# A change to a kernel

A Trainium2 kernel in raw Bass. Each change is traced through the code before it is run; then its result is given, and at the end why.

## The inputs

From the reference program:

~~~python
D_MODEL = 1024
BATCH = 1
SEQ = 2048
DEPTH = 1
D_MIX = D_MODEL
NORM_EPS = 1e-6
GLA_HEADS = 4
GLA_DK = 64
GLA_DV = 128
GLA_KW = GLA_HEADS * GLA_DK
GLA_VW = GLA_HEADS * GLA_DV
GLA_GATE_RANK = 16
GLA_TAU = 16.0
GLA_CHUNK = 64
RWKV_HEAD = 64
RWKV_W = D_MIX - GLA_VW
RWKV_HEADS = RWKV_W // RWKV_HEAD
RWKV_DECAY_RANK = 64
RWKV_A_RANK = 64
RWKV_GN_EPS = 64e-5
GLA_SPLITS = (GLA_KW, GLA_KW, GLA_VW, GLA_GATE_RANK, GLA_VW)
RWKV_SHIFT_SPLITS = (RWKV_W, RWKV_W, RWKV_W, RWKV_DECAY_RANK, RWKV_A_RANK)
GLA_IN = sum(GLA_SPLITS)
RWKV_SHIFT_W = sum(RWKV_SHIFT_SPLITS)
RWKV_IN = RWKV_SHIFT_W + RWKV_W
IN_WIDTH = GLA_IN + RWKV_IN
GRID_W = 64
CTX_LEN = 256
N_MIXERS = 3
MIX_SHORTCONV = 0
MIX_HYENA = 1
MIX_ATTN = 2
CONV_W = 3
EPS = 1e-6
HY_ORDER = 2
HY_EMB = 33
HY_BANDS = (HY_EMB - 1) // 2
HY_FILTER_HIDDEN = 64
HY_FAST_DECAY = 0.3
HY_SLOW_DECAY = 1.5
HY_TARGET = 1e-2
HEAD_DIM = 128
N_Q_HEADS = D_MODEL // HEAD_DIM
N_KV_HEADS = 2
AXIS_DIM = HEAD_DIM // 2
def setup_inputs(seed=0):
    out = dict(first_inputs(seed))
    for name, value in second_inputs(seed + 1).items():
        if name != "x":
            out[name + "_2"] = value
    return out
def setup_inputs(seed=0):
    import zlib
    import numpy as np
    out = dict(_drawn_inputs(seed))
    spreads = {}
    factors = {'gla_gate_bias': 3.004,
     'rwkv_w_up': 3.572,
     'rwkv_a0': 3.399,
     'rwkv_k_k': 2.676,
     'rwkv_ln_w': 2.889,
     'rwkv_ln_b': 6.505,
     'ada_b_2': 3.568,
     'norm_g_2': 4.091}
    for name, (base, spread) in spreads.items():
        noise = np.random.default_rng([zlib.crc32(name.encode()), seed]).standard_normal(out[name].shape)
        drawn = base * np.exp(spread * noise) if base else spread * noise
        out[name] = jnp.asarray(drawn.astype(out[name].dtype))
    for name, factor in factors.items():
        out[name] = (out[name] * factor).astype(out[name].dtype)
    return out
~~~

## The kernel

This version passes the check below. Parts that the changes do not touch are left out, as marked.

~~~python
from contextlib import ExitStack
import numpy as np
import concourse.bass as bass
from concourse import mybir
F32 = mybir.dt.float32
U32 = mybir.dt.uint32
ALU = mybir.AluOpType
ACT = mybir.ActivationFunctionType
AX = mybir.AxisListType
P = 128
T = 2048
D = 1024
KD = D // P
TT = T // P
EARLY = 4
Q = 4
QT = T // Q
# ... lines 18 to 25 left out
NE, CAP = 16, 256
# ... lines 27 to 43 left out
        s = signal if signal is not None else self.chain
        self.n[s.num] = self.n.get(s.num, 0) + 1
        instruction.then_inc(s, 1)
        self.engine.wait_ge(s, self.n[s.num])
def semaphores(nc, ctx, names):
    return {name: ctx.enter_context(nc.semaphore(f"{ctx.name}_{name}")) for name in names}
def meet(nc, s):
    numbers = [x.num for x in s.values()]
    nc.all_engine_barrier(sems_to_clear=range(min(numbers), max(numbers) + 1))
class Phase(ExitStack):
    def __init__(self, name):
        super().__init__()
# ... lines 56 to 61 stand in the diff
def rwkv(nc, k, x, norm_w_col, c_col, w_in, w_up, a_up, cols, mu_lora_col, mT):
    HP, NT, NG = 4, 16, 32
    F32R = mybir.dt.float32r
    BF16 = mybir.dt.bfloat16
    wv = w_in.rearrange("(kb p) n -> p kb n", p=P)
    with Phase("rw") as ctx:
        s = semaphores(nc, ctx, [
            "small", "ones", "silu", "derived", "x0", "x1", "x2", "x3", "xsq", "xvar", "xsd", "rstd", "scaled", "scaled_a", "x_turned", "h", "h_hi", "h_lo_p", "h_lo_v",
            "hs0", "hs1", "hs2", "hs3", "w0", "w1", "w_hi", "w_lo", "job",
            "lraw", "lmix", "lora", "tw", "sw", "ta", "cs", "pcs", "exps", "r_exp", "raw", "mixed", "kk", "kk_sq", "ssq",
            "k_forms", "r_form", "rk", "n2_part", "n2", "tg", "gate", "bonus", "pre",
            "chain_v",
            "tr", "tr_kept", "sc", "sc_half", "sc_kept", "nil", "nt0", "nt", "t_turned", "corner", "corner_kept", "t", "nil_across", "nt_raw", "t_raw", "e", "e_kept", "dt",
            "x", "x_kept", "wu", "wu_kept", "gh", "q_part", "gh_kept", "state_mm", "state", "y_in", "y_first", "y", "y_kept",
            "centred", "ysq", "yvar", "ysd", "ynorm", "out", "stored"])
# ... lines 77 to 80 left out
        wraw = [sb(nc, ctx, f"w_loaded{i}", [P, KD, P]) for i in range(NRAW)]
# ... lines 82 to 84 left out
        par = sb(nc, ctx, "head_params", [P, HP, 12])
# ... lines 86 to 92 left out
        raws = [sb(nc, ctx, f"raw{i}", [P, QT]) for i in range(2)]
# ... lines 94 to 123 left out
        x_in, hs_out = [s[f"x{i}"] for i in range(4)], [s[f"hs{i}"] for i in range(4)]
        w_raw_in = (s["w0"], s["w1"])
# ... lines 126 to 131 left out
        job, before = {}, []
# ... lines 133 to 159 left out
        with nc.Block() as block:
            @block.tensor
            def _(pe):
# ... lines 163 to 181 left out
                def product(i, name, parts):
# ... lines 183 to 187 left out
                    hi, lo = w_hi[n % 3], w_lo[n % 3]
                    for part in parts:
# ... lines 190 to 192 left out
                        for kb in range(4 * part, 4 * part + 4):
                            nc.tensor.matmul(psum, lo[:, kb, :], h_hi[:, kb, :], start=(kb == 0), stop=False)
                            nc.tensor.matmul(psum, hi[:, kb, :], h_lo[:, kb, :], start=False, stop=False)
                            mm = nc.tensor.matmul(psum, hi[:, kb, :], h_hi[:, kb, :], start=False, stop=(kb == KD - 1))
# ... lines 197 to 441 left out
            def _(sp):
                for t in range(4):
                    sp.dma_start(xt[:, t, :], x[0, t * P:(t + 1) * P, :]).then_inc(x_in[t], 16)
# ... lines 445 to 449 left out
                sp.dma_start(par[:], cols.rearrange("h p c -> p h c")).then_inc(s["small"], 16)
# ... lines 451 to 464 left out
                def load_x(q):
                    sp.wait_ge(s["h_lo_p"], 4 * q)
                    sp.wait_ge(s["h_lo_v"], 4 * q)
                    for n in range(4):
                        sp.wait_ge(hs_out[n], 32 * q)
                        sp.dma_start(xt[:, n, :], x[0, (4 * q + n) * P:(4 * q + n + 1) * P, :]).then_inc(x_in[n], 16)
                def store(i):
                    sp.wait_ge(s["out"], i + 1)
                    sp.dma_start(mT[i % HP + 4][:, i // HP * QT:(i // HP + 1) * QT], ob[:]).then_inc(s["stored"], 16)
# ... lines 474 to 478 left out
                for g in slots:
                    i, half = tile_of(g)
                    for part in range(5):
                        if half == 0 and part == 0 and 0 <= i - 4 < NT:
                            store(i - 4)
# ... lines 484 to 490 left out
                sp.wait_ge(s["stored"], 16 * NT)
# ... lines 492 to 494 left out
            def _(act):
# ... lines 496 to 503 left out
                def square_x(t):
                    act.wait_ge(x_in[t % 4], t // 4 * 16 + 16)
# ... lines 506 to 523 left out
                def keep_block(i, name):
# ... lines 525 to 527 left out
                    if name == "lr":
                        if q:
                            act.wait_ge(s["stored"], 16 * (i - 3))
# ... lines 531 to 537 left out
                    else:
                        m = ("k", "r", "v").index(name)
                        n, mu = 3 * i + m, par[:, i % HP, (1, 0, 2)[m]:(1, 0, 2)[m] + 1]
# ... lines 541 to 543 left out
                        nc.scalar.activation(carry[:, (q + 1) % 2, i % HP, m:m + 1], psum[:, QT - 1:QT], ACT.Copy, scale=mu).then_inc(s["raw"], 1)
# ... lines 545 to 570 left out
                def keys(i):
# ... lines 572 to 575 left out
                    nc.scalar.activation(kk[:], kx[:], ACT.Copy, scale=par[:, i % HP, 5:6]).then_inc(s["kk"], 1)
                    nc.scalar.activation(sq[:], kx[:], ACT.Square, scale=par[:, i % HP, 5:6]).then_inc(s["kk_sq"], 1)
# ... lines 578 to 683 left out
            def _(dve):
# ... lines 685 to 696 left out
                def keep_lo(x):
# ... lines 698 to 700 left out
                    at = (slice(None), slice(4 * b, 4 * b + 4), slice(n % 4 * P, n % 4 * P + P))
                    nc.vector.tensor_tensor(h_lo[at], staged(x), h_hi[at].bitcast(F32), ALU.subtract).then_inc(s["h_lo_v"], 1)
# ... lines 703 to 711 left out
                def mix_raw(i, name, dst):
# ... lines 713 to 715 left out
                    dve.wait_ge(s["raw"], n + 1)
# ... lines 717 to 738 left out
                def bonus_terms(i):
                    go.settle()
                    dve.wait_ge(s["ssq"], i + 1)
                    go.put(nc.vector.scalar_tensor_tensor(rk[:], r[:], par[:, i % HP, 7:8], a[:], ALU.mult, ALU.mult), s["rk"])
# ... lines 743 to 780 left out
                def keep_final(i):
                    go.settle()
                    dve.wait_ge(s["job"], job[("y", i)] + 1)
                    wait_for(dve, s["stored"], i * 16)
                    go.put(nc.vector.scalar_tensor_tensor(ob[:], psum_of(("y", i)), par[:, i % HP, 8:9], bonus[i % 3][:], ALU.mult, ALU.add), s["pre"])
                def finish(i):
                    go.settle()
                    go.put(nc.vector.scalar_tensor_tensor(ob[:], ob[:], par[:, i % HP, 9:10], sg[i % 3][:], ALU.add, ALU.mult), s["out"])
# ... lines 789 to 897 left out
                go.put(nc.vector.tensor_scalar(drv[:, :, 0:2], par[:, :, 3:5], 0.5, None, ALU.mult))
                go.put(nc.vector.tensor_scalar(drv[:, :, 2:3], par[:, :, 6:7], 0.5, None, ALU.mult))
                go.put(nc.vector.tensor_scalar(drv[:, :, 3:4], par[:, :, 6:7], -0.5, 1.0, ALU.mult, ALU.add))
                go.put(nc.vector.tensor_scalar(drv[:, :, 4:5], par[:, :, 1:2], -1.0, 1.0, ALU.mult, ALU.add))
                go.put(nc.vector.tensor_scalar(drv[:, :, 5:6], par[:, :, 0:1], -1.0, 1.0, ALU.mult, ALU.add))
                go.put(nc.vector.tensor_scalar(drv[:, :, 6:7], par[:, :, 2:3], -1.0, 1.0, ALU.mult, ALU.add))
# ... lines 904 to 952 left out
            def _(pool):
# ... lines 954 to 959 left out
                def keep_lo(x):
                    n, b = x // 2, x % 2
                    pool.wait_ge(s["h_hi"], x // 8 * 8 + 4 * b + n % 4 + 1)
                    at = (slice(None), slice(4 * b, 4 * b + 4), slice(n % 4 * P, n % 4 * P + P))
                    nc.gpsimd.tensor_tensor(h_lo[at], staged(x), h_hi[at].bitcast(F32), ALU.subtract).then_inc(s["h_lo_p"], 1)
# ... lines 965 to 1027 left out
def gla(nc, k, w_in, gate_up, gate_bias_col, norm_col, mT, ada_w, ada_b):
    F32R = mybir.dt.float32r
    wv = w_in.rearrange("(kb p) n -> p kb n", p=P)
    NU, NB = 2 * Q, 6
    with Phase("gl") as ctx:
        s = semaphores(nc, ctx, [
            "wl", "par", "wl_hi", "wl_lo", "w0", "w1", "w_hi", "w_lo", "h0", "h1", "h_hi", "h_lo", "h_free", "job",
# ... lines 1035 to 1037 left out
        wraw = [sb(nc, ctx, f"w_loaded{i}", [P, KD, P]) for i in range(2)]
# ... lines 1039 to 1068 left out
        h_in, w_raw_in, ada_in, stored = (s["h0"], s["h1"]), (s["w0"], s["w1"]), (s["ada_w0"], s["ada_w1"]), (s["stored0"], s["stored1"])
        job, before = {}, []
        def halves_of(n):
            name = blocks[n % NB]
            if name[0] == "v":
                at = (slice(None), slice(None), slice(int(name[1]) * P, int(name[1]) * P + P))
                return v_hi[at], v_lo[at]
# ... lines 1076 to 1085 left out
        with nc.Block() as block:
            @block.tensor
            def _(pe):
# ... lines 1089 to 1098 left out
                def channel_product(u, name, hi, lo, rows, first, last):
                    psum = begin((name, u))
                    for kb in range(KD):
                        if first:
                            h_ready(u, kb)
                        nc.tensor.matmul(psum[0:rows, :], lo[:, kb, :], h_hi[:, kb, :], start=(kb == 0), stop=False)
                        nc.tensor.matmul(psum[0:rows, :], hi[:, kb, :], h_lo[:, kb, :], start=False, stop=False)
                        mm = nc.tensor.matmul(psum[0:rows, :], hi[:, kb, :], h_hi[:, kb, :], start=False, stop=(kb == KD - 1))
# ... lines 1107 to 1180 left out
                for u in range(NU):
# ... lines 1182 to 1184 left out
                    if u == 0:
                        pe.wait_ge(s["par"], 64)
# ... lines 1187 to 1212 left out
            def _(sp):
# ... lines 1214 to 1233 left out
                def store(c):
                    gp, q = divmod(c, Q)
                    for h in range(2):
                        sp.wait_ge(s["out"], 2 * c + h + 1)
                        sp.dma_start(mT[2 * gp + h][:, q * QT:(q + 1) * QT], ob[h][:]).then_inc(stored[h], 16)
                sp.dma_start(wl[:], wv[:, :, GLA_LR:GLA_LR + RANK]).then_inc(s["wl"], 16)
                load_h(0, 0)
                sp.dma_start(gup[:], gate_up).then_inc(s["par"], 16)
                for g in range(2):
                    sp.dma_start(gb[:, g:g + 1], gate_bias_col[g]).then_inc(s["par"], 16)
                sp.dma_start(nw[:], norm_col).then_inc(s["par"], 16)
# ... lines 1245 to 1250 left out
                for u in range(NU):
# ... lines 1252 to 1267 left out
                    if u:
                        store(u - 1)
                ada_last(1)
                store(NU - 1)
                sp.wait_ge(s["ada_stored"], 32)
                for h in range(2):
                    sp.wait_ge(stored[h], 16 * NU)
            @block.scalar
            def _(act):
# ... lines 1277 to 1357 left out
                act.wait_ge(s["par"], 64)
# ... lines 1359 to 1404 left out
            def _(dve):
                go = Line(dve, s["chain_v"])
                def low_w(n):
                    dve.wait_ge(s["w_hi"], n + 1)
                    hi, lo = halves_of(n)
                    nc.vector.tensor_tensor(lo, wraw[n % 2][:], hi.bitcast(F32), ALU.subtract).then_inc(s["w_lo"], 1)
# ... lines 1411 to 1456 left out
                def combine(c):
# ... lines 1458 to 1463 left out
                    for h in range(2):
                        dve.wait_ge(s["mult"], 2 * c + h + 1)
                        wait_for(dve, stored[h], 16 * c)
# ... lines 1467 to 1538 left out
def is_first(t):
    return isinstance(t, int) and t == 0
def is_tile(t):
    return not isinstance(t, int) or 0 <= t < TT
class Ahead:
    def __init__(self, nc, ctx, w_in):
        F32R = mybir.dt.float32r
        shapes = [("hT", [P, KD, T]), ("x", [P, KD, EARLY * P]), ("first_w", [P, KD, P])]
        with Phase("plain") as plain:
            self.plain, self.raw, self.w_raw = [sb(nc, plain, n, shape) for n, shape in shapes]
        self.lo, self.x_hi, self.w_lo = [sb(nc, ctx, f"{n}_split", shape, F32R) for n, shape in shapes]
        self.w_hi = sb(nc, ctx, "first_w_hi", [P, KD, P], F32R)
        self.w_next = w_in.rearrange("(kb p) n -> p kb n", p=P)[:, :, D:D + P]
    def tile(self, t):
        return self.x_hi[:, :, bass.ds(t * P, P)]
    def passes(self, nc, psum, hi, lo, q):
        for kb in range(KD):
            x_hi, x_lo = self.x_hi[:, kb, q * QT:(q + 1) * QT], self.lo[:, kb, q * QT:(q + 1) * QT]
            nc.tensor.matmul(psum, lo[:, kb, :], x_hi, start=(kb == 0), stop=False)
            nc.tensor.matmul(psum, hi[:, kb, :], x_lo, start=False, stop=False)
            mm = nc.tensor.matmul(psum, hi[:, kb, :], x_hi, start=False, stop=(kb == KD - 1))
        return mm
def out_product(nc, k, mT, w, resid, gate_row, norm_row, scale_row, shift_row, store, turn_dst, g_col, cols_dram, final, ahead=None):
    first = final is not None
    mv = mT.rearrange("kb p t -> p kb t")
    at = lambda t: bass.ds(t * P, P)
    wv = w.rearrange("(kb p) n -> p kb n", p=P)
    F32R = mybir.dt.float32r
    with Phase("op" if first else "oq") as ctx:
        names = ["w0", "w1", "w2", "w3", "w_hi", "w_lo", "rows", "m0", "m1", "m_hi", "m_lo", "x0", "x1", "y", "y_read", "lat", "sq", "var", "sd", "rstd",
                 "sq2", "var2", "sd2", "rstd2", "scaled", "cols", "cols_turned", "shift", "gain", "gain_row", "h", "turned", "kept", "st_lat0", "st_lat1",
                 "next_w", "next_w_hi", "next_w_lo", "x_hi", "x_lo"]
        if not first:
            names += ["logit", "largest", "less", "exp", "sum", "aff", "st_h0", "st_h1"]
        s = semaphores(nc, ctx, names)
# ... lines 1574 to 1580 stand in the diff
        junk = sb(nc, ctx, "square", [P, D])
        stat = sb(nc, ctx, "stat", [P, 2, 8])
        row_a = sb(nc, ctx, "row_a", [P, D])
        raw = [raw[0], raw[1], h[:].rearrange("p a (b n) -> p (a b) n", n=512), raw[0]]
        early = [False]
        w_hi, w_lo = [sb(nc, ctx, n, [P, KD, D], F32R) for n in ("w_hi", "w_lo")]
        m_hi, m_lo = [[sb(nc, ctx, f"{n}{i}", [P, KD, P], F32R) for i in range(2)] for n in ("m_hi", "m_lo")]
        if first:
            gain, shift, g_sb = [sb(nc, ctx, n, [P, KD]) for n in ("gain1", "shift1", "norm_g_cols")]
            cols = sb(nc, ctx, "mod_cols", [2 * KD, P])
        if not first:
            gated = sb(nc, ctx, "gated", [P, D])
# ... lines 1593 to 1595 left out
            lg = sb(nc, ctx, "softmax", [P, 2, NE])
            ls = sb(nc, ctx, "softmax_stat", [P, 2, 4])
            router = sb(nc, ctx, "router", [P, KD, NE])
        ROWS = 32 if first else 96
        bank = k.bank
        m_in, x_in, st_lat = (s["m0"], s["m1"]), (s["x0"], s["x1"]), (s["st_lat0"], s["st_lat1"])
        st_h = None if first else (s["st_h0"], s["st_h1"])
        half = lambda b: slice(b * 512, (b + 1) * 512)
        hidden = ahead.plain if first else None
        quarter = lambda c: (slice(None), slice(c % 2 * 4, c % 2 * 4 + 4), half(c // 2))
        loaded = (s["w0"], s["w1"], s["w2"], s["w3"])
# ... lines 1607 to 1617 stand in the diff
                    sp.dma_start(cols[:], cols_dram).then_inc(s["cols"], 16)
                    sp.dma_start(row_a[:], norm_row.to_broadcast([P, D])).then_inc(s["rows"], 16)
# ... lines 1620 to 1625 stand in the diff
                    sp.dma_start(gated[:], norm_row.to_broadcast([P, D])).then_inc(s["rows"], 16)
# ... lines 1627 to 1633 stand in the diff
                        sp.wait_ge(s["lat"], t)
                        sp.dma_start(store[at(t - 1), :], x[:, 1 - odd, :]).then_inc(st_lat[1 - odd], 16)
                        if not first:
                            sp.wait_ge(s["h"], t)
                            sp.dma_start(k.h2[at(t - 1), :], h[:, 1 - odd, :]).then_inc(st_h[1 - odd], 16)
                    if is_tile(t + 1):
                        if is_tile(t - 1):
                            sp.wait_ge(st_lat[1 - odd], (pair + odd) * 16)
                            sp.wait_ge(s["h"], t)
                        sp.dma_start(x[:, 1 - odd, :], resid[at(t + 1), :]).then_inc(x_in[1 - odd], 16)
                each_step(sp, step)
# ... lines 1645 to 1649 left out
            def _(pe):
# ... lines 1651 to 1659 left out
                def step(t, odd, pair):
                    if is_tile(t):
# ... lines 1662 to 1667 left out
                    if first and isinstance(t, int) and TT <= t < TT + EARLY // 4:
                        q = t - TT
                        pe.wait_ge(s["x_lo"], EARLY)
                        pe.wait_ge(s["next_w_lo"], 1)
                        pe.wait_ge(s["y_read"], 2 * TT - 3 + q)
                        ahead.passes(nc, bank[q][:], ahead.w_hi, ahead.w_lo, q)
                    if is_tile(t - 2):
# ... lines 1675 to 1683 left out
                    if is_tile(t):
                        product(t, odd, 1)
                    if not first:
                        if is_tile(t - 2):
                            pe.wait_ge(s["kept"], 2 * t - 2)
                            wait_for(pe, s["exp"], t - 2)
                            for kb in range(KD):
                                mm = nc.tensor.matmul(bank[6][:, 0:NE], hT2[:, kb, :], router[:, kb, :], start=(kb == 0), stop=(kb == KD - 1))
                            mm.then_inc(s["logit"], 1)
                each_step(pe, step, early)
            @block.scalar
            def _(act):
                def split(t, odd, pair):
                    act.wait_ge(m_in[odd], pair * 16 + 16)
                    wait_for(act, s["y"], 2 * t - 2)
                    nc.scalar.activation(m_hi[odd][:], mt[odd][:], ACT.Copy).then_inc(s["m_hi"], 1)
                def root_mean(t, odd, c, sq, var, sd):
# ... lines 1701 to 1711 stand in the diff
                        split(t + 1, 1 - odd, pair + odd)
                    if not first and is_tile(t - 3):
                        act.wait_ge(s["less"], t - 2)
                        wait_for(act, s["aff"], t - 4)
                        nc.scalar.activation(lg[:, 1 - odd, :], bank[6][:, 0:NE], ACT.Exp, bias=ls[:, 1 - odd, 0:1],
                                             accum_out=ls[:, 1 - odd, 1:2]).then_inc(s["exp"], 1)
                    if is_tile(t):
                        if first:
                            act.wait_ge(s["y_read"], 2 * t + 2)
                        else:
                            act.wait_ge(s["lat"], t + 1)
                        wait_for(act, s["sq2"] if first else s["sq"], t)
                        root_mean(t, odd, 0, s["sq"], s["var"], s["sd"])
                        if first and early[0] and is_tile(t - 2):
                            act.wait_ge(s["kept"], 2 * t - 2)
                            nc.scalar.activation(ahead.tile(t - 2), hidden[:, :, at(t - 2)], ACT.Copy).then_inc(s["x_hi"], 1)
                        if first and isinstance(t, int) and t == 3:
                            act.wait_ge(s["next_w"], 16)
                            nc.scalar.activation(ahead.w_hi[:], ahead.w_raw[:], ACT.Copy).then_inc(s["next_w_hi"], 1)
                        if first:
                            act.wait_ge(s["lat"], t + 1)
# ... lines 1733 to 1735 left out
            def _(dve):
                def split(t, odd):
                    dve.wait_ge(s["m_hi"], t + 1)
                    nc.vector.tensor_tensor(m_lo[odd][:], mt[odd][:], m_hi[odd][:].bitcast(F32), ALU.subtract).then_inc(s["m_lo"], 1)
# ... lines 1740 to 1745 left out
                def keep(t):
                    for b in range(2):
                        dve.wait_ge(s["turned"], 2 * t + b + 1)
                        if first:
                            for j in range(4):
                                kb = 4 * b + j
                                ins = nc.vector.tensor_scalar(hidden[:, kb, at(t)], bank[4 + b][:, j * P:(j + 1) * P],
# ... lines 1753 to 1757 left out
                def softmax(t, odd, pair):
# ... lines 1759 to 1765 left out
                    nc.vector.tensor_scalar(turn_dst[:, odd, :].rearrange("p t e -> p (t e)")[:, bass.ds(pair * NE, NE)], lg[:, odd, :], ls[:, odd, 3:4], None, ALU.mult).then_inc(s["aff"], 1)
                for c in range(4):
                    dve.wait_ge(s["w_hi"], c + 1)
                    nc.vector.tensor_tensor(w_lo[quarter(c)], raw[c], w_hi[quarter(c)].bitcast(F32), ALU.subtract).then_inc(s["w_lo"], 1)
# ... lines 1770 to 1773 left out
                if not first:
                    nc.vector.scalar_tensor_tensor(row_g[:], row_g[:], 1.0, gated[:], ALU.add, ALU.mult).then_inc(s["gain_row"], 1)
                    dve.wait_ge(s["gain_row"], 1)
                def step(t, odd, pair):
                    if is_tile(t + 1):
# ... lines 1779 to 1785 left out
                    for b in range(2):
                        if is_tile(t):
                            if b == 0:
                                dve.wait_ge(x_in[odd], pair * 16 + 16)
# ... lines 1790 to 1792 left out
                            else:
                                wait_for(dve, s["lat"], t)
                                nc.vector.tensor_tensor(gated[:, half(b)], bank[2 * odd + b][:], row_a[:, half(b)], ALU.mult).then_inc(s["y_read"], 1)
                        if b == 0:
                            if is_tile(t - 2):
                                keep(t - 2)
                            if not first and is_tile(t - 3):
                                softmax(t - 3, 1 - odd, pair - 2 + odd)
                    if is_tile(t):
                        if not first:
                            dve.wait_ge(s["y_read"], 2 * t + 2)
                            nc.vector.tensor_tensor(x[:, odd, :], x[:, odd, :], gated[:], ALU.add).then_inc(s["lat"], 1)
                    if is_tile(t):
                        inverse_root(t, odd, 0, s["sq"], s["var"], s["sd"], s["rstd"])
                        if first:
                            nc.vector.scalar_tensor_tensor(x[:, odd, :], x[:, odd, :], stat[:, odd, 3:4], row_a[:], ALU.mult, ALU.mult).then_inc(s["lat"], 1)
                            inverse_root(t, odd, 4, s["sq2"], s["var2"], s["sd2"], s["rstd2"])
                        wait_for(dve, s["turned"], 2 * t - 2)
                        if first:
                            nc.vector.tensor_scalar(h[:, odd, :], x[:, odd, :], stat[:, odd, 7:8], None, ALU.mult).then_inc(s["h"], 1)
                            if early[0] and is_tile(t - 2):
                                dve.wait_ge(s["x_hi"], t - 1)
                                nc.vector.tensor_tensor(ahead.lo[:, :, at(t - 2)], hidden[:, :, at(t - 2)], ahead.tile(t - 2).bitcast(F32), ALU.subtract).then_inc(s["x_lo"], 1)
                            if isinstance(t, int) and t == 3:
                                dve.wait_ge(s["next_w_hi"], 1)
                                nc.vector.tensor_tensor(ahead.w_lo[:], ahead.w_raw[:], ahead.w_hi[:].bitcast(F32), ALU.subtract).then_inc(s["next_w_lo"], 1)
                        else:
                            if is_tile(t - 2):
                                dve.wait_ge(st_h[odd], pair * 16)
                            nc.vector.scalar_tensor_tensor(h[:, odd, :], x[:, odd, :], stat[:, odd, 3:4], row_g[:], ALU.mult, ALU.mult).then_inc(s["scaled"], 1)
                            dve.wait_ge(s["scaled"], t + 1)
# ... lines 1824 to 1839 stand in the diff
        AT = (D, 2 * D, 0)
        loads = (s["w0"], s["w1"], s["w2"])
        of = lambda q: slice(q * QT, (q + 1) * QT)
        DONE = EARLY // 4
        x_hi = [ahead.x_hi[:, :, of(q)] for q in range(DONE)] + [x[:] for x in late]
        plain, hT = ahead.plain, ahead.lo
        def split_hi(act, cb, i):
            act.wait_ge(loads[i], cb * 16 + (16 if i else 0))
            nc.scalar.activation(w_hi[i][:], raw[i][:], ACT.Copy).then_inc(s["hi"], 1)
        def split_lo(dve, cb, i):
            dve.wait_ge(s["hi"], cb * 3 + i)
            nc.vector.tensor_tensor(w_lo[i][:], raw[i][:], w_hi[i][:].bitcast(F32), ALU.subtract).then_inc(s["lo"], 1)
        with nc.Block() as block:
            @block.sync
            def _(sp):
                for i in range(1, 3):
                    sp.dma_start(raw[i][:], wv[:, :, AT[i]:AT[i] + P]).then_inc(loads[i], 16)
                sp.dma_start(cw[:].rearrange("p (b c) -> p b c", c=3), conv_col.rearrange("b p c -> p b c")).then_inc(s["par"], 16)
                def store(cb):
                    sp.wait_ge(s["out"], cb * Q + Q)
                    sp.dma_start(zT[cb], acc[:]).then_inc(s["stored"], 16)
                with sp.Fori(0, KD - 1) as cb:
                    for i in range(3):
# ... lines 1863 to 1870 stand in the diff
                    for i in range(3):
                        wait_for(pe, s["lo"], cb * 3 + i)
                        for q in range(Q):
                            if is_first(cb) and i == 0 and q < DONE:
                                continue
                            if i == 0:
                                wait_for(pe, s["out"], cb * Q)
                            elif i == 1:
                                wait_for(pe, s["gated"], cb * Q)
                            else:
                                pe.wait_ge(s["c_kept"], cb * Q + q + 1)
                            for kb in range(KD):
                                if is_first(cb) and i == 0 and kb % (KD // 2) == 0:
                                    pe.wait_ge(s["x_lo"], 2 * (q - DONE) + kb // (KD // 2) + 1)
                                psum, x = bank[4 * (i % 2) + q][:], x_hi[q][:, kb, :]
                                nc.tensor.matmul(psum, w_lo[i][:, kb, :], x, start=(kb == 0), stop=False)
                                nc.tensor.matmul(psum, w_hi[i][:, kb, :], hT[:, kb, of(q)], start=False, stop=False)
# ... lines 1888 to 1893 left out
            def _(act):
                for q in range(DONE, Q):
                    for kb in (slice(0, KD // 2), slice(KD // 2, KD)):
                        nc.scalar.activation(x_hi[q][:, kb, :], plain[:, kb, of(q)], ACT.Copy).then_inc(s["x_hi"], 1)
                split_hi(act, 0, 1)
                split_hi(act, 0, 2)
                def turn(cb, last):
                    wait_for(act, s["conv"], cb * 3)
                    for q in range(Q):
                        wait_for(act, s["u"], cb * 3 * Q + q + 1 - DONE)
                        nc.scalar.activation(gv[:, 1 + q * QT:1 + (q + 1) * QT], bank[q][:], ACT.Copy).then_inc(s["c_kept"], 1)
# ... lines 1905 to 1912 left out
            def _(dve):
                nc.vector.memset(gv[:, 0:1], 0.0).then_inc(s["edges"], 1)
                nc.vector.memset(gv[:, T + 1:T + 2], 0.0).then_inc(s["edges"], 1)
                for q in range(DONE, Q):
                    for n, kb in enumerate((slice(0, KD // 2), slice(KD // 2, KD))):
                        dve.wait_ge(s["x_hi"], 2 * (q - DONE) + n + 1)
                        nc.vector.tensor_tensor(hT[:, kb, of(q)], plain[:, kb, of(q)], x_hi[q][:, kb, :].bitcast(F32), ALU.subtract).then_inc(s["x_lo"], 1)
                split_lo(dve, 0, 1)
                split_lo(dve, 0, 2)
                dve.wait_ge(s["par"], 16)
                dve.wait_ge(s["edges"], 2)
                def turn(cb, last):
                    if not last:
                        split_lo(dve, cb + 1, 0)
                    for q in range(Q):
                        dve.wait_ge(s["c_kept"], cb * Q + q + 1)
                        dve.wait_ge(s["u"], (cb * 3 + 1) * Q + q + 1 - DONE)
                        qs = slice(1 + q * QT, 1 + (q + 1) * QT)
                        nc.vector.tensor_tensor(gv[:, qs], gv[:, qs], bank[4 + q][:], ALU.mult).then_inc(s["gated"], 1)
                    wait_for(dve, s["stored"], cb * 16)
                    dve.wait_ge(s["gated"], cb * Q + Q)
                    tap = lambda c: cw[:, bass.ds(cb * 3 + c, 1)]
                    nc.vector.tensor_scalar(acc[:], gv[:, 0:T], tap(0), None, ALU.mult).then_inc(s["conv"], 1)
                    for c in (1, 2):
                        dve.wait_ge(s["conv"], cb * 3 + c)
                        nc.vector.scalar_tensor_tensor(acc[:], gv[:, c:T + c], tap(c), acc[:], ALU.mult, ALU.add).then_inc(s["conv"], 1)
                    if not last:
                        split_lo(dve, cb + 1, 1)
                    dve.wait_ge(s["conv"], cb * 3 + 3)
                    for q in range(Q):
                        dve.wait_ge(s["u"], (cb * 3 + 2) * Q + q + 1 - DONE)
                        nc.vector.tensor_tensor(acc[:, of(q)], acc[:, of(q)], bank[q][:], ALU.mult).then_inc(s["out"], 1)
# ... lines 1945 to 1951 left out
def choose(nc, k, aff, made, scratch, marks, beside):
    ROUNDS = 8
    BF16 = mybir.dt.bfloat16
    with Phase("ch") as ctx:
        s = semaphores(nc, ctx, ["consts", "chain_v", "spread", "counted", "summed", "listed", "before", "placed", "turned"])
        same = sb(nc, ctx, "same_expert", [P, 2 * P])
        seg, hi, key, gt, eq, gs, qs, pick = [scratch[:, n // 4, n % 4 * 256:n % 4 * 256 + 256] for n in range(8)]
# ... lines 1959 to 1969 left out
        with nc.Block() as block:
            @block.sync
            def _(sp):
# ... lines 1973 to 1975 left out
            def _(act):
                beside.scalar(act)
            @block.vector
            def _(dve):
                go = Line(dve, s["chain_v"])
                tokens = aff[:].rearrange("p h s e -> p (h s) e")
# ... lines 1982 to 2025 left out
                go(nc.vector.tensor_copy(hi, bits[:]))
                search(hi, 0)
                go(nc.vector.tensor_scalar(bits[:], seg.bitcast(U32), 32767, None, ALU.bitwise_and))
                go(nc.vector.tensor_scalar(key, bits[:], 1.0, None, ALU.add))
                go(nc.vector.scalar_tensor_tensor(key, hi, low[:, 0:1], key, ALU.is_equal, ALU.mult))
                go(nc.vector.tensor_scalar(gt, hi, low[:, 0:1], 65536.0, ALU.is_gt, ALU.mult))
# ... lines 2032 to 2049 left out
                nc.vector.tensor_copy(made.at[:].rearrange("p t e -> p (t e)"), bank[2][:, 0:256]).then_inc(made.s["at"], 1)
                made.first(dve)
            @block.tensor
            def _(pe):
                for h in range(2):
                    mm = nc.tensor.transpose(bank[0][:, h * P:(h + 1) * P], aff[:, h, :, :].rearrange("p s e -> p (s e)"), k.ident)
# ... lines 2056 to 2070 left out
class Choice:
    def __init__(self, nc, ctx, k, s, idx_all, gate_all):
        self.nc, self.k, self.s = nc, k, s
        self.at = sb(nc, ctx, "place_in_list", [P, TT, NE])
# ... lines 2075 to 2083 left out
    def begin(self, dve, e):
        nc, s = self.nc, self.s
        wait_for(dve, s["listed"], e)
        nc.vector.tensor_copy(self.at_now[:], self.at[:, :, bass.ds(e, 1)].rearrange("p t e -> p (t e)")).then_inc(s["now"], 1)
# ... lines 2088 to 2104 left out
    def first(self, dve):
        dve.wait_ge(self.s["at"], 1)
# ... lines 2107 to 2111 left out
def experts(nc, k, wg, wu, wd, aff, idx_all, gate_all, out):
# ... lines 2113 to 2115 left out
    CH, LOADED, SPLIT, W = 12, 4, 6, KD * 256
    F32R = mybir.dt.float32r
    with Phase("ex") as ctx:
        s = semaphores(nc, ctx, ["row", "load0", "load1", "load2", "load3", "hi", "lo", "used", "turned", "x_hi", "x_lo", "gu", "silu",
                                 "hid", "hid_hi", "hid_lo", "y", "ys", "idx", "gates", "consts", "parts", "at", "now", "hot", "listed", "chosen", "gate"])
        gathered = [ctx.enter_context(nc.semaphore(f"gathered{h}")) for h in range(2)]
        sent = [ctx.enter_context(nc.semaphore(f"sent{h}")) for h in range(2)]
        mark = sb(nc, ctx, "mark", [P, 1])
        raw = sb(nc, ctx, "w_loaded", [P, LOADED, W])
# ... lines 2125 to 2127 left out
        x_hi = sb(nc, ctx, "x_hi", [P, KD, CAP], F32R)
        x_lo = sb(nc, ctx, "x_lo", [P, KD, CAP], F32R)
# ... lines 2130 to 2142 left out
        def load(sp, e, c):
            views = (gv, uv) if c < CH else (gv[1:], uv[1:])
            c = c % CH
            dst = raw[:, c % LOADED, :]
# ... lines 2147 to 2153 left out
        def split_hi(act, e, c):
            act.wait_ge(loads[c % LOADED], e * 48 + 16 * (c // LOADED + 1))
            nc.scalar.activation(w_hi[c % SPLIT][:], raw[:, c % LOADED, :], ACT.Copy).then_inc(s["hi"], 1)
        def split_lo(dve, e, c):
            dve.wait_ge(s["hi"], e * CH + c + 1)
            nc.vector.tensor_tensor(w_lo[c % SPLIT][:], raw[:, c % LOADED, :], w_hi[c % SPLIT][:].bitcast(F32), ALU.subtract).then_inc(s["lo"], 1)
# ... lines 2160 to 2174 left out
        class Beside:
            def sync(self, sp):
                sp.dma_start(made.place[:], k.mask_in[:, k.row_at:k.row_at + 2 * TT]).then_inc(s["consts"], 16)
                for c in range(SPLIT):
                    if c >= LOADED:
                        sp.wait_ge(s["lo"], c - LOADED + 1)
                    load(sp, 0, c)
                sp.dma_start(g2[:], k.ada_dram[1:2, 2 * D:3 * D].to_broadcast([P, D])).then_inc(s["row"], 16)
# ... lines 2183 to 2185 left out
            def vector(self, dve, r):
                c, piece = divmod(r - 3, 3)
                if 0 <= c < LOADED:
                    of = slice(piece * 704, min(piece * 704 + 704, W))
                    if piece == 0:
                        dve.wait_ge(s["hi"], c + 1)
                    ins = nc.vector.tensor_tensor(w_lo[c][:, of], raw[:, c, of], w_hi[c][:, of].bitcast(F32), ALU.subtract)
                    if piece == 2:
                        ins.then_inc(s["lo"], 1)
        choose(nc, k, aff, made, xg, sl, Beside())
        with nc.Block() as block:
            @block.sync
            def _(sp):
                def turn(e, last, c0=0):
                    for c in range(c0, CH - LOADED if last else CH):
                        sp.wait_ge(s["lo"], e * CH + c + 1)
# ... lines 2202 to 2207 left out
            def _(pool):
# ... lines 2209 to 2237 left out
            def _(pe):
# ... lines 2239 to 2241 left out
                def turn(e, last):
                    pe.wait_ge(s["x_lo"], e * 4 + 4)
                    for f in range(KD):
# ... lines 2245 to 2250 left out
                        for half in range(2):
                            c = 2 * q + half
                            if f % 2 == 0:
                                pe.wait_ge(s["lo"], e * CH + c + 1)
                            for kb in range(KD):
                                o = kb * 256 + (f % 2) * P
                                mm = passes(bank[2 * (f % 2) + half][:, 0:CAP], w_hi[c % SPLIT][:, o:o + P], w_lo[c % SPLIT][:, o:o + P],
                                            x_hi[:, kb, :], x_lo[:, kb, :], kb == 0, kb == KD - 1)
# ... lines 2259 to 2267 left out
                    for f in range(KD):
                        c = 8 + f // 2
                        pe.wait_ge(s["hid_lo"], e * KD + f + 1)
                        if f % 2 == 0:
                            pe.wait_ge(s["lo"], e * CH + c + 1)
# ... lines 2273 to 2284 left out
            def _(act):
                def keep(n, at, src):
                    nc.scalar.activation(x_hi[at], src, ACT.Copy).then_inc(s["x_hi"], 1)
                def first(n, at, src):
                    act.wait_ge(s["turned"], n + 1)
                    keep(n, at, src)
                each_turned(first)
                def turn(e, last):
# ... lines 2293 to 2304 left out
                    if not last:
                        def following(n, at, src):
                            act.wait_ge(s["turned"], e * 4 + 5 + n)
                            keep(n, at, src)
# ... lines 2309 to 2316 left out
            def _(dve):
                nc.vector.memset(ys[:], 0.0).then_inc(s["ys"], 1)
                dve.wait_ge(s["row"], 16)
                def keep(n, at, src):
                    nc.vector.tensor_tensor(x_lo[at], src, x_hi[at].bitcast(F32), ALU.subtract).then_inc(s["x_lo"], 1)
                def first(n, at, src):
                    dve.wait_ge(s["x_hi"], n + 1)
                    keep(n, at, src)
# ... lines 2325 to 2327 left out
                def turn(e, last):
# ... lines 2329 to 2347 left out
                    if not last:
                        def following(n, at, src):
                            dve.wait_ge(s["x_hi"], e * 4 + 5 + n)
                            keep(n, at, src)
# ... lines 2352 to 2368 left out
def mask_constants():
# ... lines 2370 to 2383 left out
    place, at, cols = {}, 0, []
    for name in MASKS:
        a = parts[name].astype(np.float32)
        place[name] = (at, a.shape[1])
        at += a.shape[1]
        cols.append(a)
    return np.ascontiguousarray(np.concatenate(cols, 1)), place, at
def hybrid_conv_moe(nc, x, norm_w_col, w_in, gate_up, gate_bias_col, gla_norm_col, mu_lora_col, w_up, a_up,
                    rwkv_cols, w_out, final_norm, c_col, ada_w, ada_b, ada_b_col, norm_g, norm_g_col,
                    sc_w_in, sc_conv_col, sc_w_out, router, wg, wu, wd, masks, out):
    _, place, _ = mask_constants()
# ... lines 2395 to 2400 left out
    lat = nc.dram_tensor("lat_dram", [T, D], F32).ap()
    mT = nc.dram_tensor("merged_dram", [KD, P, T], F32).ap()
    zT = nc.dram_tensor("z_dram", [KD, P, T], F32).ap()
# ... lines 2404 to 2406 left out
    k.bank = [k.psum[:, i * 512:(i + 1) * 512] for i in range(8)]
    with Phase("mixers") as top:
        k.mask_sb = sb(nc, top, "masks", [P, width])
        k.mask = lambda name: k.mask_sb[:, place[name][0]:place[name][0] + place[name][1]]
        k.ident = k.mask_sb[:, 0:P]
        k.ones = sb(nc, top, "ones", [P, C])
        k.chunk_ones = k.ones
        k.c_sb = sb(nc, top, "c_cols", [P, KD])
        rwkv(nc, k, x, norm_w_col, c_col, w_in[0], w_up[0], a_up[0], rwkv_cols, mu_lora_col, mT)
        gla(nc, k, w_in[0], gate_up[0], gate_bias_col, gla_norm_col, mT, ada_w[0], ada_b)
        hidden = top.enter_context(Phase("hidden"))
# ... lines 2418 to 2424 stand in the diff
        idx_all = sb(nc, top, "idx_all", [P, 2 * NE])
        gate_all = sb(nc, top, "gate_all", [P, 2 * NE])
        k.ident = mask2[:]
        out_product(nc, k, zT, sc_w_out[0], lat, row(2), norm_g[0, 1:2, :], row(4), row(3), out[0], aff, None, None, None)
        experts(nc, k, wg, wu, wd, aff, idx_all, gate_all, out[0])
def lay_out(inputs):
    f = lambda name: np.ascontiguousarray(inputs[name])
    col = lambda v, n: np.ascontiguousarray(v.reshape(n, P).T)
    mu = f("rwkv_mu")[0]
    hp = lambda v: v.reshape(4, P)
    zero = np.zeros((4, P), np.float32)
    params = [hp(mu[0:512]), hp(mu[512:1024]), hp(mu[1024:1536]), hp(f("rwkv_w0")[0]), hp(f("rwkv_a0")[0]),
              hp(f("rwkv_k_k")[0]), hp(f("rwkv_k_a")[0]), hp(f("rwkv_r_k")[0].reshape(-1)),
              hp(f("rwkv_ln_w")[0]), hp(f("rwkv_ln_b")[0]), zero, zero]
    ada_b = f("ada_b_2")
    return {
        "x": f("x"), "norm_w_col": col(f("norm_w")[0], KD), "w_in": f("w_in"), "gate_up": f("gla_gate_up"),
        "gate_bias_col": np.ascontiguousarray(f("gla_gate_bias")[0].reshape(2, P, 1)),
        "gla_norm_col": np.ascontiguousarray(f("gla_norm_w")[0].reshape(P, 1)),
        "mu_lora_col": np.ascontiguousarray(mu[1536:1664].reshape(P, 1)), "w_up": f("rwkv_w_up"), "a_up": f("rwkv_a_up"),
        "rwkv_cols": np.ascontiguousarray(np.stack(params, -1)), "w_out": f("w_out"),
        "final_norm": np.ascontiguousarray(f("final_norm_w").reshape(1, D)), "c_col": col(f("c_2")[0], KD),
        "ada_w": f("ada_w_2"), "ada_b": ada_b, "ada_b_col": col(ada_b[0, 0:2 * D], 2 * KD), "norm_g": f("norm_g_2"),
        "norm_g_col": col(f("norm_g_2")[0, 0], KD), "sc_w_in": f("sc_w_in_2"),
        "sc_conv_col": np.ascontiguousarray(f("sc_conv_2")[0].reshape(3, KD, P).transpose(1, 2, 0)),
        "sc_w_out": f("sc_w_out_2"), "router": np.ascontiguousarray(f("moe_router_2")[0]),
        "wg": f("moe_w_gate_2"), "wu": f("moe_w_up_2"), "wd": f("moe_w_down_2"), "masks": mask_constants()[0],
    }
def kernel(**inputs):
# ... lines 2454 to 2457 left out
    for name, a in lay_out(inputs).items():
        arrays[f"in_{name}"] = a
        args.append(nc.dram_tensor(f"in_{name}", a.shape, mybir.dt.from_np(a.dtype), kind="ExternalInput").ap())
# ... lines 2461 to 2464 left out
~~~

## The check

Each version is built for the chip and then run in the instruction-level simulator with its race detector on. The run must end, and the outputs must be finite and agree with the reference within bounds. A version can fail by a data race, a semaphore race, a deadlock, NaN or inf, wrong values, a read of memory that it has not written, or a refusal by the build. The simulator fills memory that was never written with NaN and refuses most reads of bytes that still belong to an earlier tile. The race detector takes semaphore waits and drains, with what follows from them, as order. Queue order serves between TensorE's matmuls and transposes, except in the row-tile case below; on another engine it does not order a compute instruction's write after an earlier compute instruction's read, whatever the distance. It also counts as data races, when nothing orders them, two engines on one PSUM bank and 32-partition quadrant, reads included; two matmuls from different row tiles of one tiling mode into one bank and quadrant; and two Pool instructions in which different Q7 cores both read or both write the same 16 partitions, the cores being counted from each operand's start partition. A wait on an engine's compute instruction covers its earlier compute instructions. Most reads of SBUF or PSUM bytes last written under another tensor's name are refused, padding included.

## Change 1, to the kernel above

~~~diff
--- before.py
+++ after.py
@@ -56,6 +56,8 @@
         self.name = name
 def sb(nc, ctx, name, shape, dt=F32):
     return ctx.enter_context(nc.sbuf_tensor(f"{ctx.name}_{name}", shape, dt))
+def sb_end(nc, ctx, name, shape, dt=F32):
+    return ctx.enter_context(nc.sbuf_tensor(f"{ctx.name}_{name}", shape, dt, side="right"))
 def wait_for(engine, semaphore, value):
     if not isinstance(value, int) or value > 0:
         engine.wait_ge(semaphore, value)
@@ -1574,7 +1576,7 @@
         if first:
             raw = [ahead.raw[:, 4 * i:4 * i + 4, :] for i in range(2)]
         else:
-            raw = [sb(nc, ctx, f"w_loaded{i}", [P, 4, 512])[:] for i in range(2)]
+            raw = [sb_end(nc, ctx, f"w_loaded{i}", [P, 4, 512])[:] for i in range(2)]
         mt = [sb(nc, ctx, f"m_tile{i}", [P, KD, P]) for i in range(2)]
         x = sb(nc, ctx, "x_tile", [P, 2, D])
         h = sb(nc, ctx, "h_tile", [P, 2, D])
@@ -1607,11 +1609,13 @@
         with nc.Block() as block:
             @block.sync
             def _(sp):
-                for c in range(4):
+                if not first:
+                    sp.dma_start(mt[0][:], mv[:, :, at(0)]).then_inc(m_in[0], 16)
+                for c in range(0 if first else 2, 4):
                     if c == 3:
                         sp.wait_ge(s["w_lo"], 1)
                     sp.dma_start(raw[c], wv[quarter(c)]).then_inc(loaded[c], 16)
-                    if c == 0:
+                    if first and c == 0:
                         sp.dma_start(mt[0][:], mv[:, :, at(0)]).then_inc(m_in[0], 16)
                         sp.dma_start(x[:, 0, :], resid[at(0), :]).then_inc(x_in[0], 16)
                 if first:
@@ -1620,6 +1624,8 @@
                     sp.dma_start(g_sb[:], g_col).then_inc(s["rows"], 16)
                     sp.dma_start(ahead.w_raw[:], ahead.w_next).then_inc(s["next_w"], 16)
                 else:
+                    sp.dma_start(mt[1][:], mv[:, :, at(1)]).then_inc(m_in[1], 16)
+                    sp.dma_start(x[:, 0, :], resid[at(0), :]).then_inc(x_in[0], 16)
                     sp.dma_start(k.ident, k.mask_in[:, 0:P]).then_inc(s["rows"], 16)
                     sp.dma_start(row_a[:], gate_row.to_broadcast([P, D])).then_inc(s["rows"], 16)
                     sp.dma_start(row_g[:], scale_row.to_broadcast([P, D])).then_inc(s["rows"], 16)
@@ -1627,7 +1633,7 @@
                     sp.dma_start(row_s[:], shift_row.to_broadcast([P, D])).then_inc(s["rows"], 16)
                     sp.dma_start(router[:], k.router.rearrange("(kb p) n -> p kb n", p=P)).then_inc(s["rows"], 16)
                 def step(t, odd, pair):
-                    if is_tile(t + 1):
+                    if is_tile(t + 1) and (first or not is_first(t)):
                         wait_for(sp, s["m_lo"], t)
                         sp.dma_start(mt[1 - odd][:], mv[:, :, at(t + 1)]).then_inc(m_in[1 - odd], 16)
                     if is_tile(t - 1):
@@ -1701,11 +1707,13 @@
                     nc.scalar.activation(junk[:], x[:, odd, :], ACT.Square, accum_out=stat[:, odd, c:c + 1]).then_inc(sq, 1)
                     act.wait_ge(var, t + 1)
                     nc.scalar.activation(stat[:, odd, c + 2:c + 3], stat[:, odd, c + 1:c + 2], ACT.Sqrt).then_inc(sd, 1)
-                act.wait_ge(loaded[0], 16)
+                if first:
+                    act.wait_ge(loaded[0], 16)
                 nc.scalar.activation(w_hi[quarter(0)], raw[0], ACT.Copy).then_inc(s["w_hi"], 1)
                 split(0, 0, 0)
                 for c in range(1, 4):
-                    act.wait_ge(loaded[c], 16)
+                    if first or c > 1:
+                        act.wait_ge(loaded[c], 16)
                     nc.scalar.activation(w_hi[quarter(c)], raw[c], ACT.Copy).then_inc(s["w_hi"], 1)
                 def step(t, odd, pair):
                     if is_tile(t + 1):
@@ -1824,16 +1832,18 @@
                             nc.vector.tensor_tensor(h[:, odd, :], h[:, odd, :], row_s[:], ALU.add).then_inc(s["h"], 1)
                 each_step(dve, step, early)
         meet(nc, s)
-def short_conv(nc, k, ahead, w_in, conv_col, zT):
+def short_conv(nc, k, ahead, w_in, conv_col, zT, w_out):
     wv = w_in.rearrange("(kb p) n -> p kb n", p=P)
     F32R = mybir.dt.float32r
     with Phase("sc") as ctx:
-        s = semaphores(nc, ctx, ["w0", "w1", "w2", "par", "x_hi", "x_lo", "hi", "lo", "u", "c_kept", "edges", "gated", "conv", "out", "stored"])
+        s = semaphores(nc, ctx, ["w0", "w1", "w2", "par", "x_hi", "x_lo", "hi", "lo", "u", "c_kept", "edges", "gated", "conv", "out", "stored", "next_w"])
         raw = [sb(nc, ctx, f"w_loaded{i}", [P, KD, P]) for i in range(3)]
         w_hi = [ahead.w_hi] + [sb(nc, ctx, f"w_hi{i}", [P, KD, P], F32R) for i in range(1, 3)]
         w_lo = [ahead.w_lo] + [sb(nc, ctx, f"w_lo{i}", [P, KD, P], F32R) for i in range(1, 3)]
         late = [sb(nc, ctx, f"x_hi{q}", [P, KD, QT], F32R) for q in range(EARLY // 4, Q)]
         cw = sb(nc, ctx, "conv_cols", [P, KD * 3])
+        next_w = [sb_end(nc, ctx, f"next_w{i}", [P, 4, 512]) for i in range(2)]
+        w_next = w_out.rearrange("(kb p) n -> p kb n", p=P)
         gv = sb(nc, ctx, "gated", [P, T + 2])
         acc = sb(nc, ctx, "conv", [P, T])
         bank = k.bank
@@ -1863,8 +1873,13 @@
                         wait_for(sp, s["lo"], cb * 3 + i)
                         sp.dma_start(raw[i][:], wv[:, :, bass.ds(cb * P + (AT[i] + P), P)]).then_inc(loads[i], 16)
                     store(cb)
-                store(KD - 1)
-                sp.wait_ge(s["stored"], KD * 16)
+                for i in range(2):
+                    sp.dma_start(next_w[i][:], w_next[:, 4 * i:4 * i + 4, 0:512]).then_inc(s["next_w"], 16)
+                for q in range(Q):
+                    sp.wait_ge(s["out"], (KD - 1) * Q + q + 1)
+                    sp.dma_start(zT[KD - 1][:, of(q)], acc[:, of(q)]).then_inc(s["stored"], 16)
+                sp.wait_ge(s["next_w"], 32)
+                sp.wait_ge(s["stored"], (KD - 1 + Q) * 16)
             @block.tensor
             def _(pe):
                 def turn(cb):
@@ -2418,7 +2433,7 @@
         ahead = Ahead(nc, hidden, sc_w_in[0])
         row = lambda n: k.ada_dram[n // 3:n // 3 + 1, n % 3 * D:n % 3 * D + D]
         out_product(nc, k, mT, w_out[0], x[0], None, final_norm, None, None, lat, None, norm_g_col, k.ada_dram[0:1, 0:2 * D].rearrange("o (b p) -> (o b) p", p=P), True, ahead)
-        short_conv(nc, k, ahead, sc_w_in[0], sc_conv_col, zT)
+        short_conv(nc, k, ahead, sc_w_in[0], sc_conv_col, zT, sc_w_out[0])
     with Phase("moe") as top:
         mask2 = sb(nc, top, "ident2", [P, P])
         aff = sb(nc, top, "affinity", [P, 2, TT // 2, NE])
~~~

### Trace

1. The hunks, in order.
- Hunk 1 adds `sb_end`, an SBUF allocation with `side="right"`.
- Hunk 2: in the second `out_product` (phase "oq"), `raw` becomes `oq_w_loaded0/1`, [P, 4, 512] fp32, allocated by `sb_end`.
- Hunk 3: for `not first`, `mt[0]` is loaded first, and the weight loop runs only c = 2, 3. Semaphores `m_in[0]`, `loaded[c]`, `w_lo`.
- Hunk 4: for `not first`, adds the loads of `mt[1]` (`m_in[1]`) and `x[:, 0, :]` (`x_in[0]`) after the weight loop, ahead of the load of `k.ident`.
- Hunk 5: the step's load of `mt[1 - odd]` is skipped at t = 0 for `not first`.
- Hunk 6: ScalarE's waits on `loaded[0]` and `loaded[1]` go for `not first`.
- Hunk 7: `short_conv` takes `w_out`, a semaphore `next_w`, and tensors `sc_next_w0/1`, [P, 4, 512], by `sb_end`.
- Hunk 8: two loads into `next_w`; the last store of `zT` is cut into Q = 4 stores; new final waits.
- Hunk 9: the call passes `sc_w_out[0]`.

2. The first `out_product` (`first` = True). The loop is `range(0, 4)`, `first and c == 0` holds as before, the step condition reduces to `is_tile(t + 1)`, and both ScalarE waits stay. This call emits the same instructions as before.

3. Space in `short_conv`. `next_w` adds 2 × 4 × 512 × 4 = 16,384 bytes per partition. The printed live tensors, in KiB: `Ahead` keeps `lo` 8 × 2048 × 4 = 64, `x_hi` 8 × 512 × 4 = 16, `w_lo` 4, `w_hi` 4, so 88. The phase "plain" is closed before those are allocated, so its tensors add nothing of their own. `short_conv` has `raw` 12, `w_hi` 8, `w_lo` 8, `late` 3 × 16 = 48, `cw` 96 bytes, `gv` 8,200 bytes, `acc` 8, so about 92.1. That gives about 180.1, and 196.1 with `next_w`. The Trainium skill's page "SBUF — State Buffer" gives about 208 KiB usable. That leaves near 12 KiB for `mask_sb`, `ones` and `c_sb`; the widths of `mask_sb` and `ones` are on lines left out, so the total cannot be closed. A refusal for space is possible but not shown.

4. Does `next_w` overlap `plain`? `ahead.plain` shares addresses with what follows it: `lo`, `x_hi`, `w_lo` have the same shapes as `plain`, `raw`, `w_raw`, 84 KiB on the left. `next_w` lies at the other end, so its bytes are free ones in this phase. Earlier phases that used those bytes ended before; the first `out_product` closes with `meet(nc, s)`.

5. The loads of `next_w`. `w_next[:, 4 * i:4 * i + 4, 0:512]` has shape [128, 4, 512] fp32 and matches the tensor. In `out_product`, `quarter(0)` is blocks 0:4, `half(0)` = 0:512, and `quarter(1)` is blocks 4:8, columns 0:512. The slices agree for i = 0, 1. Both loads increment `next_w` by 16, and the single wait is for the sum, 32, which only both completions can meet. No other instruction in `short_conv` touches these tensors.

6. The split store. VectorE writes `acc[:, of(q)]` and increments `out` once per q, so block cb, quarter q brings it to cb × 4 + q + 1. For cb = 7 the waits are 29, 30, 31, 32, each covering the write of its quarter. The store of quarter 0 reads columns 0:512 while VectorE writes 512:1024: disjoint. `stored` receives 7 × 16 = 112 from the loop and 4 × 16 = 64 more, 176 = (7 + 4) × 16, equal to the final wait.

7. Can VectorE's wait on `stored` be met by the new increments? For cb = 7 it waits for 112 before writing `acc`. The new stores wait on `out` ≥ 29, which VectorE raises only after that wait has passed. So 112 is met only by the seven loop stores, and the suspicion closes on `sp.wait_ge(s["out"], (KD - 1) * Q + q + 1)`.

8. The `mt` and `x` loads of "oq". `m_in[0]` is 16 after tile 0; `split(0, 0, 0)` waits 16. `m_in[1]` is 16 after the hoisted load of tile 1; at t = 0 `split(1, 1, 0)` waits 0 × 16 + 16 = 16. The removed step load carried `wait_for(sp, s["m_lo"], 0)`, an empty wait. At t = 1 the load of tile 2 into `mt[0]` waits `m_lo` ≥ 1 and brings `m_in[0]` to 32; `split(2, 0, 1)` waits 32. At t = 14 tile 15 brings `m_in[1]` to 128 = 7 × 16 + 16. The skip needs t = 0 to be a Python int; `each_step` is left out. `x[:, 0, :]` is still loaded once, with VectorE waiting `x_in[0]` ≥ 16.

9. The remaining weight loads. c = 2 writes `raw[2]`, the view of `h`, and ScalarE still waits `loaded[2]`. c = 3 writes `raw[3]` = `raw[0]` after `w_lo` ≥ 1; that increment follows VectorE's read of `raw[0]`, which waited `w_hi` ≥ 1, ScalarE's read. The overwrite is ordered.

10. Who writes `oq_w_loaded0` before its first read? The first ScalarE instruction shown is `nc.scalar.activation(w_hi[quarter(0)], raw[0], ACT.Copy)`, now with no wait. With the loop starting at c = 2, no instruction writes `raw[1]` in this phase. The only write of `raw[0]` is at c = 3, and by step 9 it comes after this read. The change relies on the two right-side tensors landing on the bytes of `sc_next_w0/1`: same side, size and order. If they do, the values are the right quarters, completed at `sp.wait_ge(s["next_w"], 32)`.

11. Does that read meet the check? `sb_end` names a tensor `f"{ctx.name}_{name}"`, so the bytes were last written as `sc_next_w0` and are read as `oq_w_loaded0`, a new allocation made after phase "sc" closed. The check refuses most reads of bytes last written under another tensor's name. If the addresses did not coincide, the bytes would still be unwritten under this name, and the class is the same.

12. Does the passing code not alias in the same way? `plain` and `lo` overlap, but `keep` writes `hidden` = `ahead.plain` and later reads go through `plain`: the same name for write and read. `ahead.raw` is likewise loaded and read as `ahead.raw`. Here the name changes between write and read, so that pattern gives no cover. VectorE's subtraction from `raw[0]` and both reads of `raw[1]` have the same fault, later.

13. Weighing. The counts in `short_conv` and the hoisted loads agree. A build refusal, for space or for `side="right"`, would come first, but the printed lines do not show one, and the Trainium skill does not say anything of that argument. The read in steps 10 and 11 occurs on every schedule. The forecast is a refused read of `oq_w_loaded0`, still holding `sc_next_w0`'s data, at the first ScalarE copy of the second `out_product`.

Verdict before the run: it reads memory that it has not written, or goes out of bounds (chance of passing: 7 in 100).

### Result

The version read memory that it had not written, or went out of bounds.

~~~text
RuntimeError: Attempt to read data for sbuf tensor oq_w_loaded0 (id: 171) accessed memory that's potentially conflicting with
  - sc_next_w0 (line 60, 
~~~

## Why change 1 failed

Another version passed the same check. Against the failing version:

~~~diff
--- before.py
+++ after.py
@@ -1560,7 +1560,7 @@
             nc.tensor.matmul(psum, hi[:, kb, :], x_lo, start=False, stop=False)
             mm = nc.tensor.matmul(psum, hi[:, kb, :], x_hi, start=False, stop=(kb == KD - 1))
         return mm
-def out_product(nc, k, mT, w, resid, gate_row, norm_row, scale_row, shift_row, store, turn_dst, g_col, cols_dram, final, ahead=None):
+def out_product(nc, k, mT, w, resid, gate_row, norm_row, scale_row, shift_row, store, turn_dst, g_col, cols_dram, final, ahead=None, next_w=None):
     first = final is not None
     mv = mT.rearrange("kb p t -> p kb t")
     at = lambda t: bass.ds(t * P, P)
@@ -1576,7 +1576,7 @@
         if first:
             raw = [ahead.raw[:, 4 * i:4 * i + 4, :] for i in range(2)]
         else:
-            raw = [sb_end(nc, ctx, f"w_loaded{i}", [P, 4, 512])[:] for i in range(2)]
+            raw = next_w
         mt = [sb(nc, ctx, f"m_tile{i}", [P, KD, P]) for i in range(2)]
         x = sb(nc, ctx, "x_tile", [P, 2, D])
         h = sb(nc, ctx, "h_tile", [P, 2, D])
@@ -1832,7 +1832,7 @@
                             nc.vector.tensor_tensor(h[:, odd, :], h[:, odd, :], row_s[:], ALU.add).then_inc(s["h"], 1)
                 each_step(dve, step, early)
         meet(nc, s)
-def short_conv(nc, k, ahead, w_in, conv_col, zT, w_out):
+def short_conv(nc, k, ahead, w_in, conv_col, zT, w_out, next_w):
     wv = w_in.rearrange("(kb p) n -> p kb n", p=P)
     F32R = mybir.dt.float32r
     with Phase("sc") as ctx:
@@ -1842,7 +1842,6 @@
         w_lo = [ahead.w_lo] + [sb(nc, ctx, f"w_lo{i}", [P, KD, P], F32R) for i in range(1, 3)]
         late = [sb(nc, ctx, f"x_hi{q}", [P, KD, QT], F32R) for q in range(EARLY // 4, Q)]
         cw = sb(nc, ctx, "conv_cols", [P, KD * 3])
-        next_w = [sb_end(nc, ctx, f"next_w{i}", [P, 4, 512]) for i in range(2)]
         w_next = w_out.rearrange("(kb p) n -> p kb n", p=P)
         gv = sb(nc, ctx, "gated", [P, T + 2])
         acc = sb(nc, ctx, "conv", [P, T])
@@ -1874,7 +1873,7 @@
                         sp.dma_start(raw[i][:], wv[:, :, bass.ds(cb * P + (AT[i] + P), P)]).then_inc(loads[i], 16)
                     store(cb)
                 for i in range(2):
-                    sp.dma_start(next_w[i][:], w_next[:, 4 * i:4 * i + 4, 0:512]).then_inc(s["next_w"], 16)
+                    sp.dma_start(next_w[i], w_next[:, 4 * i:4 * i + 4, 0:512]).then_inc(s["next_w"], 16)
                 for q in range(Q):
                     sp.wait_ge(s["out"], (KD - 1) * Q + q + 1)
                     sp.dma_start(zT[KD - 1][:, of(q)], acc[:, of(q)]).then_inc(s["stored"], 16)
@@ -2433,14 +2432,17 @@
         ahead = Ahead(nc, hidden, sc_w_in[0])
         row = lambda n: k.ada_dram[n // 3:n // 3 + 1, n % 3 * D:n % 3 * D + D]
         out_product(nc, k, mT, w_out[0], x[0], None, final_norm, None, None, lat, None, norm_g_col, k.ada_dram[0:1, 0:2 * D].rearrange("o (b p) -> (o b) p", p=P), True, ahead)
-        short_conv(nc, k, ahead, sc_w_in[0], sc_conv_col, zT, sc_w_out[0])
+        next_phase = Phase("next")
+        next_w = [sb_end(nc, next_phase, f"w{i}", [P, 4, 512])[:] for i in range(2)]
+        short_conv(nc, k, ahead, sc_w_in[0], sc_conv_col, zT, sc_w_out[0], next_w)
     with Phase("moe") as top:
         mask2 = sb(nc, top, "ident2", [P, P])
         aff = sb(nc, top, "affinity", [P, 2, TT // 2, NE])
         idx_all = sb(nc, top, "idx_all", [P, 2 * NE])
         gate_all = sb(nc, top, "gate_all", [P, 2 * NE])
         k.ident = mask2[:]
-        out_product(nc, k, zT, sc_w_out[0], lat, row(2), norm_g[0, 1:2, :], row(4), row(3), out[0], aff, None, None, None)
+        out_product(nc, k, zT, sc_w_out[0], lat, row(2), norm_g[0, 1:2, :], row(4), row(3), out[0], aff, None, None, None, next_w=next_w)
+        next_phase.close()
         experts(nc, k, wg, wu, wd, aff, idx_all, gate_all, out[0])
 def lay_out(inputs):
     f = lambda name: np.ascontiguousarray(inputs[name])
~~~

`short_conv` loads two weight quarters into tensors made by `sb_end(nc, ctx, f"next_w{i}", [P, 4, 512])`, named `sc_next_w0/1` and freed when phase "sc" closes. The second `out_product` allocates `oq_w_loaded0/1` and starts its load loop at c = 2, so nothing writes `raw[0]` under that name before the first read; the c = 3 load waits for `w_lo` ≥ 1. The check's rule decides: most reads of bytes last written under another tensor's name are refused. The message names this tensor pair; the reader is likely `nc.scalar.activation(w_hi[quarter(0)], raw[0], ACT.Copy)`. In the passing kernel that line was protected by the load into `raw[c]` and `act.wait_ge(loaded[0], 16)`.

The repair allocates once in `next_phase = Phase("next")`, hands the views to both functions (`raw = next_w`), and calls `next_phase.close()` after the second `out_product`. Each quarter is written and read through one live tensor, so the bytes stay reserved and no address coincidence is relied on: a cure, for `raw[1]` too.

On a chip (not run) the bytes would be the right quarters if both pairs coincide exactly; the message shows overlap only, and the barrier ending `short_conv` is left out, so harm is not settled.

The trace in hindsight. Steps 10 and 11 decided it: no write under `oq_w_loaded0` precedes the read, and the last writer was `sc_next_w0`.

The result settles the doubts of steps 3 and 13: the build accepted both the 16,384 added bytes and `side="right"`. It also shows that `oq_w_loaded0` overlaps `sc_next_w0`, which step 10 left conditional. Step 3 rested on left-out widths and step 8 on the left-out `each_step`; step 4's address claim was an inference about the allocator. The later reads named in step 12 are the same fault, and the passing version keeps those reads without the fault, since `raw = next_w` covers both tensors.

To carry over. When a load is hoisted into an earlier phase, check that the writer and the later reader use one tensor whose bytes nothing else writes in between, not two allocations expected to land on the same bytes.
